# A change to a kernel

A Trainium2 kernel in raw Bass. Each change is traced through the code before it is run; then its result is given, and at the end why.

## The inputs

From the reference program:

~~~python
D_MODEL = 1024
BATCH = 1
SEQ = 256
DEPTH = 1
HEAD_DIM = 64
FOX_HEADS = 8
NSA_HEADS = 8
NSA_KV_HEADS = 2
CMP_BLOCK = 32
CMP_STRIDE = 16
CMP_HIDDEN = 256
SLC_BLOCK = 64
SLC_TOPK = 16
WINDOW = 512
Q_BLOCK = 128
N_GROUPS = 4
EXPERTS_PER_GROUP = 4
N_EXPERTS = N_GROUPS * EXPERTS_PER_GROUP
TOP_K_IN_GROUP = 2
D_EXPERT = 512
RMS_EPS = 1e-6
NEG_INF = -1e30
FORCE_SCORE = 1e4
FOX_W = FOX_HEADS * HEAD_DIM
NSA_W = NSA_HEADS * HEAD_DIM
NSA_KV_W = NSA_KV_HEADS * HEAD_DIM
IN_COLS = (FOX_W, FOX_W, FOX_W, FOX_HEADS,
           NSA_W, NSA_KV_W, NSA_KV_W, NSA_KV_W, NSA_KV_W, NSA_KV_W, NSA_KV_W, 3 * NSA_HEADS,
           D_MODEL, D_MODEL)
D_IN = sum(IN_COLS)
DEPTH_2 = 2
EXPAND = 2
MIX_WIDTH = EXPAND * D_MODEL
HG_WIDTH = MIX_WIDTH // 2
HG_HEAD_DIM = 128
HG_HEADS = HG_WIDTH // HG_HEAD_DIM
HG_CHUNK = 64
ATT_WIDTH = MIX_WIDTH - HG_WIDTH
ATT_HEAD_DIM = 64
ATT_HEADS = ATT_WIDTH // ATT_HEAD_DIM
ATT_KV_HEADS = max(1, ATT_HEADS // 8)
WINDOW_2 = 128
def setup_inputs(seed=0):
    out = dict(first_inputs(seed))
    for name, value in second_inputs(seed + 1).items():
        if name != "x":
            out[name + "_2"] = value
    return out
def setup_inputs(seed=0):
    import zlib
    import numpy as np
    out = dict(_drawn_inputs(seed))
    spreads = {}
    factors = {'norm_mix_g': 3.344,
     'fox_q_g': 8.0,
     'fox_k_g': 8.0,
     'nsa_q_g': 8.0,
     'nsa_k_g': 8.0,
     'cmp_k_pos': 3.819,
     'b_group': 22.898,
     'b_router': 30.946,
     'lb_param_2': 50.584,
     'sinks_2': 21.055,
     'cmp_v_pos': 5.132,
     'norm_ffn_g': 3.996,
     'g_pre_2': 4.814,
     'g_post_2': 7.105,
     'g_head_2': 7.11}
    for name, (base, spread) in spreads.items():
        noise = np.random.default_rng([zlib.crc32(name.encode()), seed]).standard_normal(out[name].shape)
        drawn = base * np.exp(spread * noise) if base else spread * noise
        out[name] = jnp.asarray(drawn.astype(out[name].dtype))
    for name, factor in factors.items():
        out[name] = (out[name] * factor).astype(out[name].dtype)
    return out
~~~

## The kernel

This version passes the check below. Parts that the changes do not touch are left out, as marked.

~~~python
from contextlib import ExitStack
import numpy as np
import concourse.bass as bass
from concourse import mybir
# ... lines 5 to 10 stand in the diff
S = 256
TT = S // P
D = 1024
KT = D // P
HD = 64
PAIRS = 4
EPS = 1e-6
NEG = -1e30
# ... lines 19 to 23 left out
SWA_PAIRS = 8
LB_FLOOR = 1e-20
# ... lines 26 to 31 stand in the diff
N_PANELS = PN_L2 + LAYERS * L2_PANELS
Z5 = 288
PRM = {}
# ... lines 35 to 39 left out
    _n += _w
PRM_W = _n
# ... lines 42 to 51 stand in the diff
    def __init__(self, sem, scope, off, back=0):
        self.sem, self.scope, self.off, self.back = sem, scope, off, back
    def prev(self):
        return Token(self.sem, self.scope, self.off, 1)
class Later:
    def __init__(self):
        self.token = None
# ... lines 59 to 63 left out
class Program:
# ... lines 65 to 73 left out
    def op(self, eng, fn, waits=()):
        token = self.count(eng, 1)
        self.scope.items.setdefault(eng, []).append((fn, list(waits), eng, 1))
        return token
    def dma(self, eng, fn, sem, waits=()):
        if sem not in self.sems:
            self.sems[sem] = self.ctx.enter_context(self.nc.semaphore("dma_" + sem))
        token = self.count(sem, 16)
        self.scope.items.setdefault(eng, []).append((fn, list(waits), sem, 16))
# ... lines 83 to 157 left out
    def emit_if(self, eng, item, known):
# ... lines 159 to 161 left out
        own = [sem for sem, by in item.count.items() if by and (sem == eng or (eng == "sp" and sem.startswith("slot")))]
# ... lines 163 to 172 left out
        return any(self.uses(x, eng) if isinstance(x, Scope) else True for x in scope.items.get(eng, []))
def build(nc, panels, x_in, prm_in, lay_in, post_in, c0_in, c1_in, c2_in, out):
    ctx = ExitStack()
    with ctx:
        def sb(name, cols, dt=F32, parts=P):
            return ctx.enter_context(nc.sbuf_tensor(name, [parts, cols], dt))
        p = Program(nc, ctx)
# ... lines 180 to 186 stand in the diff
        zin = sb("zin", TT * ZB)
# ... lines 188 to 201 stand in the diff
        free = {b: [] for b in range(8)}
        def bank_waits(*bs):
            return [t for b in bs for t in free[b]]
        def tt(out_, a, b, op, waits=(), eng="dve"):
            f = V if eng == "dve" else G
            return p.op(eng, lambda *i: f.tensor_tensor(out_, a, b, op), waits)
        def ts(out_, a, s1, s2, op0, op1, waits=(), eng="dve"):
# ... lines 209 to 212 left out
        def stt(out_, a, s1, b, op0, op1, waits=()):
            return p.op("dve", lambda *i: V.scalar_tensor_tensor(out_, a, s1, b, op0, op1), waits)
        def red(out_, a, op, waits=()):
            return p.op("dve", lambda *i: V.tensor_reduce(out_, a, AX, op), waits)
        def copy(out_, a, waits=(), eng="dve"):
            if eng == "act":
                return p.op("act", lambda *i: A.activation(out_, a, ACT.Copy), waits)
            f = V if eng == "dve" else G
            return p.op(eng, lambda *i: f.tensor_copy(out_, a), waits)
        def act(out_, a, func, waits=(), **kw):
            return p.op("act", lambda *i: A.activation(out_, a, func, **kw), waits)
        def memz(ap, waits=(), eng="pool"):
            f = V if eng == "dve" else G
            return p.op(eng, lambda *i: f.memset(ap, 0.0), waits)
        def mms(triples, waits=()):
            def run(*i):
                for o, l, r, s0, s1 in triples:
                    last = T.matmul(o, l, r, start=s0, stop=s1)
                return last
            return p.op("pe", run, waits)
        def transposes(pairs, waits=()):
# ... lines 234 to 238 left out
        def bc(ap, n):
            return ap.unsqueeze(len(ap.shape)).to_broadcast(list(ap.shape) + [n])
        def prmc(name, a=0, b=None):
            lo, hi = PRM[name]
            return prm[:, lo + a:(hi if b is None else lo + b)]
        slot_ap = [ring[:, s * PANEL:(s + 1) * PANEL] for s in range(RING)]
        slot_free = [[] for _ in range(RING)]
        pos = [0]
        def load_panel(index):
            s = pos[0] % RING
            pos[0] += 1
            dst = slot_ap[s]
            t = p.dma("sp", lambda *i: nc.sync.dma_start(
                dst, panels[index(*i)] if callable(index) else panels[index]), f"slot{s}", slot_free[s])
            return dst, t, s
        def k512(ap):
            return ap.rearrange("p (k n) -> p k n", k=8)
        def k1024(ap):
            return ap.rearrange("p (k n) -> p k n", k=4)
        def fm(ap, k):
# ... lines 259 to 265 stand in the diff
            for g in list(between):
                if next(g, "end") == "end":
                    between.remove(g)
# ... lines 269 to 293 stand in the diff
            t = ts(out_, ss, 1.0 / n, EPS, ALU.mult, ALU.add, waits)
# ... lines 295 to 299 left out
        def norm_transpose(src_tokens, gain, dst_waits):
            ss, rs = stat[:, 0:2], stat[:, 2:4]
            t1 = [act(scr[:, a * D:(a + 1) * D], x3[:, a, :], ACT.Square, [*src_tokens, *dst_waits],
                      accum_out=ss[:, a:a + 1]) for a in range(TT)]
            t2 = rstd(rs, ss, D, t1)
            t3 = [ts(scr[:, a * D:(a + 1) * D], x3[:, a, :], rs[:, a:a + 1], None, ALU.mult, None, [t2, t1[a]])
                  for a in range(TT)]
            outs = []
            for b in range(4):
                q = 4 + b
# ... lines 310 to 319 stand in the diff
        t_prm = p.dma("act", lambda *i: A.dma_start(prm[:, :], prm_in), "prm")
# ... lines 321 to 326 left out
        def c1(name):
            return cst[:, C1[name][0]:C1[name][1]]
# ... lines 329 to 351 stand in the diff
            ss = stat[:, 32:32 + n].rearrange("p (a h) -> p a h", a=TT)
            t = tt(sq, view, view, ALU.mult, waits)
            t = red(ss, sq, ALU.add, [t])
            t = rstd(ss, ss, HD, [t])
# ... lines 356 to 363 stand in the diff
                t1 = transposes([(ps[:, b + i, f * S + a * P:f * S + (a + 1) * P],
                                  z3[:, a, col + (2 * i + f) * P:col + (2 * i + f + 1) * P], P)
                                 for f in range(2) for a in range(TT)], [*waits, *bank_waits(b + i)])
                t2 = ts(buf[:, i * 512:(i + 1) * 512], ps[:, b + i, :], gain, HD ** -0.5, ALU.mult, ALU.mult, [t1])
# ... lines 368 to 370 left out
        def k_side(dst, col, npair, gain, b, t):
            outs = []
            per = min(npair, 2)
            for i in range((npair + 1) // 2):
                t1 = transposes([(ps[:, b + i, f * S + a * P:f * S + (a + 1) * P],
                                  z3[:, a, col + (2 * i + f) * P:col + (2 * i + f + 1) * P], P)
                                 for f in range(per) for a in range(TT)], [t, *bank_waits(b + i)])
                for e in range(2):
                    rows = slice(e * HD, (e + 1) * HD)
                    d4 = dst[rows, 2 * i * 512:(2 * i + per) * 512].rearrange("p (f e t) -> p f e t", f=per, e=2)
                    t2 = ts(d4[:, :, e, :], ps[rows, b + i, 0:per * S].rearrange("p (f t) -> p f t", f=per),
# ... lines 382 to 386 left out
        ntri = c1("ntri")
# ... lines 388 to 394 stand in the diff
            k2 = k.rearrange("p (e t) -> p e t", e=2)
# ... lines 396 to 407 left out
            t = mms(m, [*waits, *bank_waits(2, 3)])
            sc = s_buf[:, j * 768:(j + 1) * 768]
            old = s_users[j]
            if forget:
                ts_ = []
                for a, lo, n in ((1, 0, S), (0, 512, P)):
                    for e in range(2):
# ... lines 415 to 420 stand in the diff
            b0 = 192 + 32 * j
# ... lines 422 to 424 left out
            m0 = red(mx[:, 0:2], sc[:, 512:768].rearrange("p (e t) -> p e t", e=2), ALU.max, ts_)
            if sink is not None:
                mx2 = mx.rearrange("p (a e) -> p a e", a=2)
                sk = sink.unsqueeze(1).to_broadcast([P, 2, 2])
                m0 = tt(mx2, mx2, sk, ALU.max, [m0, m1])
                x1 = tt(ex.rearrange("p (a e) -> p a e", a=2), sk, mx2, ALU.subtract, [m0])
            t = ts(ng_, mx, -1.0, None, ALU.mult, None, [m0, m1])
            last = []
# ... lines 433 to 445 left out
        def turn(job):
            j = job["j"]
            sc = s_buf[:, j * 768:(j + 1) * 768]
            t = transposes([(bank(4, 2)[:, i * P:(i + 1) * P], sc[:, i * P:(i + 1) * P], P) for i in range(6)],
                           [*job["probs"], *bank_waits(4, 5)])
# ... lines 451 to 454 left out
        def values(job, v, waits, evac):
# ... lines 456 to 464 left out
            t = mms(m, [job["pt"], *waits, *bank_waits(b)])
            pt_users[j] = [t]
            free[b] = evac(o, job["rec_ap"].rearrange("p (a e) -> p a e", a=2), [t, job["rec"]])
        t_fox = []
        fox = {}
        def fox_evac(pr):
            def evac(o, rec, w):
                e = tt(z3[:, :, ZFQ + pr * P:ZFQ + (pr + 1) * P].rearrange("p a (e d) -> p a e d", e=2), o,
                       bc(rec, HD), ALU.mult, w)
                t_fox.append(e)
                return [e]
            return evac
        jobs = []
        for pr in range(PAIRS):
            jobs.append((
                lambda pr=pr: scores(lambda a: buf_a[:, pr * S + a * P:pr * S + (a + 1) * P],
                                     fox_k[:, pr * 512:(pr + 1) * 512], fox["sides"], c1("causal"),
                                     forget=(2 * pr,)),
# ... lines 483 to 485 left out
        nsa = {"first": [], "last": []}
        def nsa_dst(r):
            return z3[:, :, ZNQ + r * P:ZNQ + (r + 1) * P].rearrange("p a (e d) -> p a e d", e=2)
# ... lines 489 to 495 stand in the diff
                    nsa["first"].append(e2)
                else:
                    e2 = tt(tmp, o, bc(f, HD), ALU.mult, [e1, *nsa["last"][-1:]])
                    nsa["last"].append(tt(nsa_dst(r), nsa_dst(r), tmp, ALU.add, [e2, *nsa["first"]]))
                return [e2]
            return evac
        for branch, kk, zv in ((1, slc_k, ZVS), (2, win_k, ZVW)):
# ... lines 503 to 509 stand in the diff
        def pipeline(jobs):
# ... lines 511 to 519 left out
        kv2 = buf_c[:, 0:1024].rearrange("p (c g t) -> p c g t", c=2, g=2)
# ... lines 521 to 527 stand in the diff
            cp = []
            for c in range(2):
                zc = (ZKC, ZVC)[c]
                t = transposes([(ps[:, 7, a * P:(a + 1) * P], z3[:, a, zc:zc + P], P) for a in range(TT)],
                               [*done_z[4], *bank_waits(7)])
# ... lines 533 to 551 left out
            for c in range(2):
                w, ready, s = load_panel(PN_CMP + c)
                w1 = w.rearrange("p (m n) -> p m n", m=16)
                t = mms([(ps[0:64, 7, 0:256], blk[c][:, m, :, :].rearrange("p g n -> p (g n)"), w1[:, m, :],
                          m == 0, m == 15) for m in range(16)], [ready, *bt[c], *bank_waits(7)])
# ... lines 557 to 582 left out
            t1 = transposes([(ps[0:64, 7, 0:64], kcn, 64)], [t1, *bank_waits(7)])
# ... lines 584 to 587 left out
            t = mms([(ps[:, 7, (a * 4 + r) * 64:(a * 4 + r + 1) * 64], buf_b[:, r * S + a * P:r * S + (a + 1) * P],
                      kc_bd, True, True) for a in range(TT) for r in range(PAIRS)], [*t_kc, *bank_waits(7)])
# ... lines 590 to 605 left out
            for a in range(TT):
                t = transposes([(ps[0:64, 7, r * P:(r + 1) * P], sc[:, (a * 4 + r) * 64:(a * 4 + r + 1) * 64], P)
                                for r in range(PAIRS)], [t_pc, *bank_waits(7)])
# ... lines 609 to 611 left out
                yield
# ... lines 613 to 624 stand in the diff
            tq = head_norm(heads(ZFQ, 8), 8, done_z[0])
# ... lines 626 to 636 left out
            t1 = ts(lx, lx, 0.0, None, ALU.min, None, [t])
# ... lines 638 to 642 left out
            t = mms([(ps[:, 6, 0:8], ntri[:, 0:P], lf2[:, 0:8], True, True),
                     (ps[:, 6, 8:16], ntri[:, P:2 * P], lf2[:, 0:8], True, False),
                     (ps[:, 6, 8:16], ntri[:, 0:P], lf2[:, 8:16], False, True)], [t_lf, *bank_waits(6)])
# ... lines 646 to 652 left out
        def nsa_sides():
# ... lines 654 to 657 left out
            ts_ = head_norm(heads(ZKS, 2), 2, done_z[4])
# ... lines 659 to 663 left out
        def block1_between():
            yield from fox_sides()
# ... lines 666 to 678 stand in the diff
        for n in range(4):
            def to_gate(b, src, t, n=n):
# ... lines 681 to 731 stand in the diff
            e = tt(xs, xs, ps[:, 4 + b, :], ALU.add, [t])
            free[4 + b] = [e]
# ... lines 734 to 741 stand in the diff
            return stat[:, at[0] - n:at[0]]
# ... lines 743 to 745 left out
        free[0] = [t]
# ... lines 747 to 754 left out
        first = c1("first").unsqueeze(1).to_broadcast([P, TT, 4])
# ... lines 756 to 797 left out
        t1 = ts(over, ps[:, 1, 8:12], -1.0, -float(P), ALU.mult, ALU.add, [t])
        free[1] = [t1]
        t1 = ts(over, over, 0.0, None, ALU.max, None, [t1])
        most = small(1)
        t1 = red(most, over, ALU.max, [t1])
# ... lines 803 to 817 left out
        def moe(chunk, waits):
# ... lines 819 to 914 left out
            for a in range(TT):
                for h in range(2):
                    b = 2 * a + h
                    t = mms([(ps[:, b, :], selT[:, g * S + a * P:g * S + (a + 1) * P],
                              rows_out[:, g * D + h * 512:g * D + (h + 1) * 512], g == 0, g == 3)
                             for g in range(4)], [e4, e5, *t_selT, *bank_waits(b)])
# ... lines 921 to 925 left out
        t_x2 = moe(0, t_x1)
        keep = pos[0]
        p.begin_if(flag[0:1, 0:1], [t_flag])
        t_x2 = moe(1, t_x2)
# ... lines 930 to 947 left out
        t_l3 = tt(kf_l, e_l, fl_l, ALU.subtract, [t_l2])
# ... lines 949 to 958 stand in the diff
        for s in range(RING):
            slot_free[s] = [*slots_pre[s], carry_slot[s]]
        x_old = [*t_x2, *carry_x]
# ... lines 962 to 988 stand in the diff
            u1, u2 = (x.rearrange("p (a h d) -> p a h d", a=TT, h=n) for x in (t1, t2))
# ... lines 990 to 1003 left out
        swa = {"out": []}
        def swa_evac(r):
            def evac(o, rec, w):
                e = tt(zb3[:, :, ZQA + r * P:ZQA + (r + 1) * P].rearrange("p a (e d) -> p a e d", e=2), o,
                       bc(rec, HD), ALU.mult, w)
                swa["out"].append(e)
                return [e]
            return evac
        def sliding():
            yield
            t_qT = []
            for a in range(TT):
                for i in range(2):
                    b = 4 + 2 * a + i
                    t = transposes([(ps[:, b, r * P:(r + 1) * P], scr[:, a * D + (4 * i + r) * P:a * D + (4 * i + r + 1) * P], P)
                                    for r in range(4)], [*t_rq, *bank_waits(b)])
# ... lines 1020 to 1035 left out
        Q, K, FG = gates[:, 0:2048], gates[:, 2048:4096], buf_d[:, :]
# ... lines 1037 to 1039 left out
        for j in range(2):
            def q_evac(b, src, t, j=j):
# ... lines 1042 to 1045 left out
            def f_evac(b, src, t, j=j):
# ... lines 1047 to 1050 left out
                for i in range(2):
                    r = slice(c + i * S, c + (i + 1) * S)
                    t_f.setdefault(j, []).append(ts(FG[:, r], FG[:, r], one_m[:, h + i:h + i + 1],
                                                    floor_[:, h + i:h + i + 1], ALU.mult, ALU.add, [e1]))
# ... lines 1055 to 1062 stand in the diff
            return Q[:, j * 1024:(j + 1) * 1024]
        def k_of(j):
# ... lines 1065 to 1067 left out
        def level(j, lv):
            r, q, k, f = rec_[j], q_of(j), k_of(j), FG[:, j * 1024:(j + 1) * 1024]
            b = 2 + 2 * j
            t = mms([(ps[:, b + n // 4, (n % 4) * P:(n % 4 + 1) * P], k[:, n * P:(n + 1) * P],
                      q[:, n * P:(n + 1) * P], True, True) for n in range(8)],
                    [*r["q"], *r["k"], *bank_waits(b, b + 1)])
# ... lines 1074 to 1092 left out
        def cross(j):
            b = 2 + j
            t = mms([(ps[:, b, h * P:(h + 1) * P], k_of(j)[:, h * S:h * S + P], q_of(j)[:, h * S + P:(h + 1) * S],
                      True, True) for h in range(4)], [*rec_[j]["q"], *rec_[j]["k"], *bank_waits(b)])
# ... lines 1097 to 1099 left out
        def hgrn_values(j):
            m0, m1 = [], []
# ... lines 1102 to 1109 left out
            t = mms(m0 + m1, [rec_[j]["cross"], *rec_[j]["am"], *t_i, *bank_waits(b, b + 1)])
            for a in range(TT):
                e = act(zb3[:, a, ZI + j * 512:ZI + (j + 1) * 512], ps[:, b + a, :], ACT.Copy, [t])
# ... lines 1113 to 1128 stand in the diff
                for j in range(2):
                    level(j, lv)
# ... lines 1131 to 1144 left out
            t = red(ss, sq, ALU.add, [t])
            t = rstd(ss, ss, P, [t])
# ... lines 1147 to 1180 stand in the diff
              for b in range(4)]
        t2 = red(sst, ssb.rearrange("p (a h) -> p a h", a=TT), ALU.add, t1)
        t2 = rstd(rst, sst, D, [t2])
        t_x3 = []
        for b in range(4):
            a, h = b // 2, b % 2
            tmp = scr[:, b * 512:(b + 1) * 512]
            xs = x_tok[:, b * 512:(b + 1) * 512]
            e = stt(tmp, ps[:, 4 + b, :], rst[:, a:a + 1], post[:, h * 512:(h + 1) * 512], ALU.mult, ALU.mult,
                    [t2, t1[b], t_post])
# ... lines 1191 to 1196 stand in the diff
        t = p.dma("sp", lambda *i: nc.sync.dma_start(out.rearrange("o (a p) d -> p (o a) d", p=P), x3), "out", t_x3)
        p.fence("sp", [t])
        block = ctx.enter_context(nc.Block())
        @block.sync
        def _(_e):
            p.emit("sp")
        @block.tensor
        def _(_e):
            p.emit("pe")
        @block.vector
        def _(_e):
            p.emit("dve")
        @block.scalar
        def _(_e):
            p.emit("act")
# ... lines 1212 to 1217 stand in the diff
    ident = np.eye(P, dtype=f)
    ntri = -(s <= np.arange(S)[None, :]).astype(f)
    def by_query(fn):
        k2, k1 = np.arange(S)[None, :], np.arange(P)[None, :]
# ... lines 1222 to 1230 stand in the diff
        dist = (s + a * P) - (n * 16 + 31)
        ok = (dist >= 0) & (n < N_CMP)
        for r in range(PAIRS):
            for g in range(2):
# ... lines 1235 to 1241 stand in the diff
    t = np.arange(P)[None, :]
# ... lines 1243 to 1250 left out
def lay_out(x):
# ... lines 1252 to 1254 left out
    fq, fk, fv, ff, nq, kc, vc, ks, vs, kw, vw, ng, ga, gb = np.split(w, cuts, axis=1)
    nq = nq.reshape(D, 2, 4, HD).transpose(0, 2, 1, 3).reshape(D, 512)
    ng = ng.reshape(D, 2, 4, 3).transpose(0, 3, 2, 1).reshape(D, 24)
    mixed = np.concatenate([kw, vw, ff, ng, np.zeros((D, 512 - Z5), w.dtype)], 1)
    def cols(m):
        n = m.shape[1] // 512
        return list(m.reshape(KT, P, n, 512).transpose(2, 1, 0, 3).reshape(n, P, PANEL))
# ... lines 1262 to 1273 stand in the diff
    for l in range(LAYERS):
        w2 = g["w_in_2"][l]
# ... lines 1276 to 1282 stand in the diff
        pan += rows(wo[1024:].reshape(2, 8, HD, D).transpose(1, 0, 2, 3).reshape(1024, D))
# ... lines 1284 to 1321 left out
~~~

## The check

Each version is built for the chip and then run in the instruction-level simulator with its race detector on. The run must end, and the outputs must be finite and agree with the reference within bounds. A version can fail by a data race, a semaphore race, a deadlock, NaN or inf, wrong values, a read of memory that it has not written, or a refusal by the build. The simulator fills memory that was never written with NaN and refuses most reads of bytes that still belong to an earlier tile.

## Change 1, to the kernel above

~~~diff
--- before.py
+++ after.py
@@ -5,6 +5,7 @@
 from concourse.alu_op_type import AluOpType as ALU
 ACT = mybir.ActivationFunctionType
 F32 = mybir.dt.float32
+F32R = mybir.dt.float32r
 U32 = mybir.dt.uint32
 AX = mybir.AxisListType.X
 P = 128
@@ -26,6 +27,8 @@
 LEVELS = 8
 RING = 3
 PANEL = 4096
+PIECE = 512
+PIECES = 5
 PN_Z, PN_GATE, PN_CMP, PN_FOX_UP, PN_NSA_UP, PN_OUT, PN_MOE = 0, 6, 10, 12, 13, 14, 16
 PN_L2 = PN_MOE + 3 * N_EXP
 L2_PANELS = 17
@@ -42,10 +45,10 @@
 PL = {"g_pre": (0, 8), "g_head": (8, 136), "sinks": (136, 152)}
 PL_IN = 152
 PL_W = PL_IN + 3 * 8
-ZB = 4352
-C1 = {"ntri": (0, 256), "causal": (256, 1024), "alibi": (1024, 4096), "cmp": (4096, 4608), "any": (4608, 4610),
-      "first": (4610, 4614), "slot": (4614, 4742)}
-C1_W = 4742
+ZB = 3328
+C1 = {"ntri": (0, 256), "causal": (256, 1024), "dist": (1024, 1792), "cmp": (1792, 2304), "any": (2304, 2306),
+      "first": (2306, 2310), "slot": (2310, 2438)}
+C1_W = 2438
 C2 = {"band": (0, 768), "cos": (768, 832), "sin": (832, 896), "level": (896, 896 + LEVELS * P)}
 C2_W = 896 + LEVELS * P
 class Token:
@@ -180,7 +183,10 @@
         V, A, T, G = nc.vector, nc.scalar, nc.tensor, nc.gpsimd
         ring = sb("ring", RING * PANEL)
         x_tok = sb("x_tok", TT * D)
-        hT = sb("hT", KT * S)
+        op_hi = sb("op_hi", KT * S, F32R)
+        op_lo = sb("op_lo", KT * S, F32R)
+        w_hi = sb("w_hi", PIECES * PIECE, F32R)
+        w_lo = sb("w_lo", PIECES * PIECE, F32R)
         ident = sb("ident", P)
         prm = sb("prm", PRM_W)
         cst = sb("cst", max(C1_W, C2_W))
@@ -188,14 +194,13 @@
         gates = sb("gates", 16 * S)
         buf_a = sb("buf_a", 1024)
         buf_b = sb("buf_b", 1024)
-        keys = sb("keys", 3072)
+        keys = sb("keys", 2560)
         buf_c = sb("buf_c", 2048)
         buf_d = sb("buf_d", 2048)
         s_buf = sb("s_buf", 2 * 768)
         pt_buf = sb("pt_buf", 2 * 768)
         scr = sb("scr", 2048)
         stat = sb("stat", 1024)
-        s_extra = sb("s_extra", 1024)
         ps = ctx.enter_context(nc.psum_tensor("ps", [P, 8, 512], F32))
         def bank(b, n=1):
             return ps[:, b, :] if n == 1 else ps[:, b:b + n, :].rearrange("p a b -> p (a b)")
@@ -259,7 +264,7 @@
             return ap.rearrange("p (k t) -> p k t", k=k)
         def tm(ap):
             return ap.rearrange("p (a n) -> p a n", a=TT)
-        hT3 = fm(hT[:, :], KT)
+        hi3, lo3 = fm(op_hi[:, :], KT), fm(op_lo[:, :], KT)
         x3 = tm(x_tok[:, :])
         between = []
         def fill():
@@ -269,25 +274,77 @@
         def fill_all():
             while between:
                 fill()
-        def proj_token(panel, n, waits, evac):
-            w, ready, s = panel
+        def split(hi, lo, src, waits, scale=None):
+            if scale is None:
+                t1 = act(hi, src, ACT.Copy, waits)
+                t2 = tt(lo, src, hi.bitcast(F32), ALU.subtract, [t1, *waits])
+            else:
+                t1 = act(hi, src, ACT.Copy, waits, scale=scale)
+                t2 = stt(lo, src, scale, hi.bitcast(F32), ALU.mult, ALU.subtract, [t1, *waits])
+            return [t1, t2]
+        def three(o, l, r, start, stop):
+            return [(o, l[0], r[0], start, False), (o, l[0], r[1], False, False), (o, l[1], r[0], False, stop)]
+        def operand(lo_col, n):
+            return op_hi[:, lo_col:lo_col + n], op_lo[:, lo_col:lo_col + n]
+        plan = []
+        current = []
+        parts = []
+        piece_free = [[] for _ in range(PIECES)]
+        n_piece = [0]
+        def ahead(n):
+            while len(parts) < n and (current or plan):
+                if not current:
+                    index, cols = plan.pop(0)
+                    w, ready, s = load_panel(index)
+                    if cols == PIECE:
+                        views = [w[:, i * PIECE:(i + 1) * PIECE] for i in range(PANEL // PIECE)]
+                    else:
+                        views = [k512(w)[:, k, 0:cols] for k in range(KT)]
+                    current.extend((v, ready, s, cols) for v in views)
+                v, ready, s, cols = current.pop(0)
+                b = n_piece[0] % PIECES
+                n_piece[0] += 1
+                hi, lo = (x[:, b * PIECE:b * PIECE + cols] for x in (w_hi, w_lo))
+                done = split(hi, lo, v, [ready, *piece_free[b]])
+                slot_free[s] = done[1:]
+                parts.append((hi, lo, done, b))
+        def take():
+            ahead(PIECES)
+            two = [parts.pop(0), parts.pop(0)]
+            def used(t):
+                for x in two:
+                    piece_free[x[3]] = [t]
+            return [(x[0], x[1]) for x in two], [t for x in two for t in x[2]], used
+        def proj_token(n, waits, evac):
             toks = []
-            for a in range(TT):
-                t = mms([(ps[:, a, 0:n], hT3[:, k, a * P:(a + 1) * P], k512(w)[:, k, 0:n], k == 0, k == KT - 1)
-                         for k in range(KT)], [ready, *waits, *bank_waits(a)])
-                free[a] = evac(a, ps[:, a, 0:n], t)
-                toks.append(t)
-                slot_free[s] = [t]
-                fill()
+            for i in range(KT // 2):
+                w, ready, used = take()
+                for a in range(TT):
+                    m = []
+                    for j in range(2):
+                        k = 2 * i + j
+                        x = (hi3[:, k, a * P:(a + 1) * P], lo3[:, k, a * P:(a + 1) * P])
+                        m += three(ps[:, a, 0:n], x, w[j], k == 0, k == KT - 1)
+                    t = mms(m, [*ready, *waits, *(bank_waits(a) if i == 0 else [])])
+                    if i == KT // 2 - 1:
+                        free[a] = evac(a, ps[:, a, 0:n], t)
+                        toks.append(t)
+                used(t)
+                if i % 2:
+                    fill()
             return toks
-        def proj_feature(panel, waits, evac):
-            w, ready, s = panel
+        def proj_feature(waits, evac):
             for b in range(2):
-                t = mms([(ps[:, b, f * S:(f + 1) * S], k512(w)[:, k, (2 * b + f) * P:(2 * b + f + 1) * P],
-                          hT3[:, k, :], k == 0, k == KT - 1) for f in range(2) for k in range(KT)],
-                        [ready, *waits, *bank_waits(b)])
+                for f in range(2):
+                    w, ready, used = take()
+                    m = []
+                    for k in range(KT):
+                        c = slice(k % 4 * P, (k % 4 + 1) * P)
+                        w_k = tuple(x[:, c] for x in w[k // 4])
+                        m += three(ps[:, b, f * S:(f + 1) * S], w_k, (hi3[:, k, :], lo3[:, k, :]), k == 0, k == KT - 1)
+                    t = mms(m, [*ready, *waits, *(bank_waits(b) if f == 0 else [])])
+                    used(t)
                 free[b] = evac(b, ps[:, b, :], t)
-                slot_free[s] = [t]
                 fill()
             return t
         def rstd(out_, ss, n, waits):
@@ -310,10 +367,11 @@
                 t = transposes([(ps[:, q, f * S + a * P:f * S + (a + 1) * P],
                                  scr[:, a * D + (2 * b + f) * P:a * D + (2 * b + f + 1) * P], P)
                                 for f in range(2) for a in range(TT)], [*t3, *bank_waits(q)])
-                t = tt(hT3[:, 2 * b:2 * b + 2, :], ps[:, q, :].rearrange("p (f t) -> p f t", f=2),
-                       bc(gain[:, 2 * b:2 * b + 2], S), ALU.mult, [t, *dst_waits])
-                free[q] = [t]
-                outs.append(t)
+                for f in range(2):
+                    k = 2 * b + f
+                    outs += split(hi3[:, k, :], lo3[:, k, :], ps[:, q, f * S:(f + 1) * S], [t, *dst_waits],
+                                  gain[:, k:k + 1])
+                free[q] = outs[-2:]
             return outs
         t_x = p.dma("act", lambda *i: A.dma_start(x3, x_in.rearrange("o (a p) d -> p (o a) d", p=P)), "x")
         t_id = p.dma("act", lambda *i: A.dma_start(ident[:, :], c0_in), "ident")
@@ -329,23 +387,25 @@
         def c2(name):
             return cst[:, C2[name][0]:C2[name][1]]
         fox_k = keys[:, 0:2048]
-        slc_k = keys[:, 2048:2560]
-        win_k = keys[:, 2560:3072]
-        t_zk = memz(keys[:, :])
+        win_k = keys[:, 2048:2560]
+        slc_k = zin[:, TT * 2848:TT * 2848 + 512]
+        memz(keys[:, :])
+        t_zk = memz(slc_k)
         p.fence("pe", [t_id])
         p.fence("dve", [t_prm])
+        plan += [(i, PIECE if i != 2 else Z5) for i in range(PN_CMP)]
         t_h = norm_transpose([t_x], prmc("g_mix"), [])
         z3 = zin[:, 0:TT * 2848].rearrange("p (a n) -> p a n", a=TT)
         ZFQ, ZFK, ZFV, ZNQ, ZKC, ZVC, ZKS, ZVS, ZKW, ZVW, ZFF, ZNG = (
             0, 512, 1024, 1536, 2048, 2176, 2304, 2432, 2560, 2688, 2816, 2824)
         done_z = {}
-        def z_panel(n, at_):
+        def z_panel(n):
             cols = 512 if n < 5 else Z5
             def to_z(a, src, t, n=n, cols=cols):
                 e = copy(z3[:, a, n * 512:n * 512 + cols], src, [t], "act" if a == 0 else "dve")
                 done_z.setdefault(n, []).append(e)
                 return [e]
-            proj_token(load_panel(at_), cols, t_h, to_z)
+            proj_token(cols, t_h, to_z)
         def head_norm(view, heads, waits):
             n = TT * heads
             sq = scr[:, 0:n * HD].rearrange("p (a h d) -> p a h d", a=TT, h=heads)
@@ -356,8 +416,6 @@
             return tt(view, view, bc(ss, HD), ALU.mult, [t])
         def heads(col, n):
             return z3[:, :, col:col + n * HD].rearrange("p a (h d) -> p a h d", h=n)
-        def transpose_pair(dst, src, b, waits):
-            pass
         def q_side(col, buf, gain, b, waits):
             outs = []
             for i in range(2):
@@ -388,7 +446,7 @@
         cq = stat[:, 112:128].rearrange("p (a h) -> p a h", a=TT)
         o_tok = {}
         job_no = [0]
-        def scores(q, k, waits, bias, forget=None, sink=None):
+        def scores(q, k, waits, bias, forget=None, sink=None, slopes=None):
             j = job_no[0] % 2
             job_no[0] += 1
             job = {"j": j}
@@ -415,6 +473,9 @@
                         r = slice(lo + e * n, lo + (e + 1) * n)
                         ts_.append(stt(sc[:, r], bank(2, 2)[:, r], cq[:, a, forget[0] + e:forget[0] + e + 1],
                                        bias[:, r], ALU.add, ALU.add, [t, fox["cum"], *old]))
+            elif slopes:
+                ts_ = [stt(sc[:, lo:lo + n], bias[:, lo:lo + n], slopes[e], bank(2, 2)[:, lo:lo + n], ALU.mult,
+                           ALU.add, [t, *old]) for e, lo, n in ((0, 0, S), (1, S, S), (0, 512, P), (1, 640, P))]
             else:
                 ts_ = [tt(sc, bank(2, 2)[:, 0:768], bias, ALU.add, [t, *old])]
             free[2] = free[3] = [ts_[-1]]
@@ -489,7 +550,7 @@
         def nsa_evac(r, branch):
             def evac(o, rec, w):
                 f = stat[:, 256 + 8 * branch:260 + 8 * branch].rearrange("p (a e) -> p a e", a=2)
-                tmp = s_extra[:, 0:256].rearrange("p (a e d) -> p a e d", a=2, e=2)
+                tmp = buf_c[:, 1216:1472].rearrange("p (a e d) -> p a e d", a=2, e=2)
                 e1 = tt(f, rec, nsa["gates"][:, :, branch, 2 * r:2 * r + 2], ALU.mult, [*w, nsa["t_gates"]])
                 if branch == 1:
                     e2 = tt(nsa_dst(r), o, bc(f, HD), ALU.mult, [e1])
@@ -503,7 +564,7 @@
             for r in range(PAIRS):
                 jobs.append((
                     lambda r=r, kk=kk: scores(lambda a: buf_b[:, r * S + a * P:r * S + (a + 1) * P], kk,
-                                                     nsa["sides"], c1("alibi")[:, r * 768:(r + 1) * 768]),
+                                             nsa["sides"], c1("dist"), slopes=[slope(e, r) for e in range(2)]),
                     lambda job, r=r, zv=zv, branch=branch: values(
                         job, lambda kt, e: z3[:, kt, zv + e * HD:zv + (e + 1) * HD],
                         [*done_z[4], *done_z[5]], nsa_evac(r, branch))))
@@ -521,7 +582,7 @@
         blk = [buf_d[:, c * 1024:(c + 1) * 1024].rearrange("p (m g n) -> p m g n", m=16, g=2) for c in range(2)]
         kc_bd = buf_c[:, 1024:1088]
         vc_bd = buf_c[0:64, 1088:1216]
-        tmp_n = s_extra[:, :]
+        tmp_n = buf_c[:, 1472:1984]
         def compression():
             t_blk0 = memz(buf_d[:, :], t_fox)
             t_z = memz(buf_c[:, 1024:1216])
@@ -613,12 +674,12 @@
             for a in range(TT):
                 t = mms([(ps[:, 7, r * P:(r + 1) * P], pct[:, (a * 4 + r) * P:(a * 4 + r + 1) * P], vc_bd, True, True)
                          for r in range(PAIRS)], [*t_p, *t_vc, *bank_waits(7)])
-                e = tt(tmp_n[:, 512:1024].rearrange("p (h d) -> p h d", h=8),
+                e = tt(tmp_n.rearrange("p (h d) -> p h d", h=8),
                        ps[:, 7, :].rearrange("p (h d) -> p h d", h=8), bc(fc3[:, a, :], HD), ALU.mult,
                        [t, t_fc, *nsa["last"][-1:]])
                 free[7] = [e]
                 dst = z3[:, a, ZNQ:ZNQ + 512]
-                e = tt(dst, dst, tmp_n[:, 512:1024], ALU.add, [e, *nsa["first"]])
+                e = tt(dst, dst, tmp_n, ALU.add, [e, *nsa["first"]])
                 nsa["last"].append(e)
                 yield
         def fox_sides():
@@ -666,13 +727,13 @@
             yield from pipeline(jobs[:PAIRS])
             between.append(compression())
             yield from pipeline(jobs[PAIRS:])
-        z_panel(0, 0)
-        z_panel(1, 1)
-        z_panel(5, 2)
+        z_panel(0)
+        z_panel(1)
+        z_panel(5)
         between.append(block1_between())
-        z_panel(2, 3)
-        z_panel(3, 4)
-        z_panel(4, 5)
+        z_panel(2)
+        z_panel(3)
+        z_panel(4)
         between.append(nsa_sides())
         g3 = fm(gates[:, :], 16)
         t_gate = {}
@@ -681,51 +742,64 @@
                 e = act(gates[:, (4 * n + 2 * b) * S:(4 * n + 2 * b + 2) * S], src, ACT.Sigmoid, [t])
                 t_gate.setdefault(n // 2, []).append(e)
                 return [e]
-            proj_feature(load_panel(PN_GATE + n), [], to_gate)
-        def turn_512(dst, col, waits, b):
+            proj_feature([], to_gate)
+        def turn_512(at_, col, waits, b):
             outs = []
             for i in range(2):
                 t1 = transposes([(ps[:, b + i, f * S + a * P:f * S + (a + 1) * P],
                                   z3[:, a, col + (2 * i + f) * P:col + (2 * i + f + 1) * P], P)
                                  for f in range(2) for a in range(TT)], [*waits, *bank_waits(b + i)])
-                t2 = copy(dst[:, i * 512:(i + 1) * 512], ps[:, b + i, :], [t1], "act" if i else "dve")
-                free[b + i] = [t2]
-                outs.append(t2)
+                t2 = split(*operand(at_ + i * 512, 512), ps[:, b + i, :], [t1])
+                free[b + i] = t2
+                outs += t2
             return outs
-        def up(panel, src, waits, which):
-            w, ready, s = panel
-            outs = []
+        def up(at_, waits, which):
+            outs, mixed, products = [], [], []
             for i in range(4):
                 b = i % 2
-                t = mms([(ps[:, b, f * S:(f + 1) * S], k1024(w)[:, k, (2 * i + f) * P:(2 * i + f + 1) * P],
-                          src[:, k * S:(k + 1) * S], k == 0, k == 3) for f in range(2) for k in range(4)],
-                        [ready, *waits, *bank_waits(b)])
-                m0 = hT[:, 2 * i * S:(2 * i + 2) * S]
-                g0 = gates[:, (8 * which + 2 * i) * S:(8 * which + 2 * i + 2) * S]
-                tmp = s_extra[:, (i % 2) * 512:(i % 2) * 512 + 512] if which else m0
-                e = tt(tmp, ps[:, b, :], g0, ALU.mult, [t, *t_gate[which], *outs[-2:-1]])
+                w, ready, used = take()
+                m = []
+                for f in range(2):
+                    for k in range(4):
+                        m += three(ps[:, b, f * S:(f + 1) * S], tuple(x[:, k * P:(k + 1) * P] for x in w[f]),
+                                   operand(at_ + k * S, S), k == 0, k == 3)
+                t = mms(m, [*ready, *waits, *bank_waits(b)])
+                used(t)
+                products.append(t)
+                g = [gates[:, (8 * n + 2 * i) * S:(8 * n + 2 * i + 2) * S] for n in range(2)]
+                e = tt(g[which], ps[:, b, :], g[which], ALU.mult, [t, *t_gate[which]])
                 free[b] = [e]
                 if which:
-                    e = tt(m0, m0, tmp, ALU.add, [e])
+                    e = tt(g[0], g[0], g[1], ALU.add, [e, t_up0[i]])
+                    mixed.append((g[0], e))
                 outs.append(e)
-                slot_free[s] = [t]
+                if which and i < 2:
+                    outs += split(*operand(i * 512, 512), g[0], [e])
                 fill()
+            if which:
+                for i in (2, 3):
+                    outs += split(*operand(i * 512, 512), mixed[i][0], [mixed[i][1], products[-1]])
             return outs
         while len(t_fox) < PAIRS:
             fill()
-        up(load_panel(PN_FOX_UP), buf_a, turn_512(buf_a, ZFQ, t_fox, 0), 0)
+        plan += [(PN_FOX_UP, PIECE), (PN_NSA_UP, PIECE), (PN_OUT, PIECE), (PN_OUT + 1, PIECE)]
+        t_up0 = up(0, turn_512(0, ZFQ, t_fox, 0), 0)
         fill_all()
-        t_mix = up(load_panel(PN_NSA_UP), buf_b, turn_512(buf_b, ZNQ, nsa["last"], 0), 1)
-        def down(panels_, lhs, waits, b0, nk):
-            for n, load in enumerate(panels_):
-                w, ready, s = load()
-                t = mms([(ps[:, b0 + 2 * a + h, :], lhs(4 * n + k, a), k1024(w)[:, k, h * 512:(h + 1) * 512],
-                          n == 0 and k == 0, n == len(panels_) - 1 and k == 3)
-                         for k in range(4) for a in range(TT) for h in range(2)],
-                        [ready, *waits, *(bank_waits(*range(b0, b0 + 4)) if n == 0 else [])])
-                slot_free[s] = [t]
+        t_mix = up(1024, turn_512(1024, ZNQ, nsa["last"], 0), 1)
+        def out_product(waits, first, last):
+            for k in range(KT):
+                w, ready, used = take()
+                m = []
+                for h in range(2):
+                    for a in range(TT):
+                        x = (hi3[:, k, a * P:(a + 1) * P], lo3[:, k, a * P:(a + 1) * P])
+                        m += three(ps[:, 4 + 2 * a + h, :], x, w[h], first and k == 0, last and k == KT - 1)
+                t = mms(m, [*ready, *waits, *(bank_waits(4, 5, 6, 7) if first and k == 0 else [])])
+                used(t)
+                if k % 2:
+                    fill()
             return t
-        t = down([lambda: load_panel(PN_OUT), lambda: load_panel(PN_OUT + 1)], lambda k, a: hT3[:, k, a * P:(a + 1) * P], t_mix, 4, 8)
+        t = out_product(t_mix, True, True)
         t_x1 = []
         for b in range(4):
             xs = x_tok[:, b * 512:(b + 1) * 512]
@@ -734,8 +808,9 @@
             t_x1.append(e)
         t_h = norm_transpose(t_x1, prmc("g_ffn"), [])
         wr = prmc("w_route").rearrange("p (k n) -> p k n", k=KT)
-        t = mms([(ps[:, 0, a * 20:(a + 1) * 20], hT3[:, k, a * P:(a + 1) * P], wr[:, k, :], k == 0, k == KT - 1)
-                 for a in range(TT) for k in range(KT)], [*t_h, *bank_waits(0)])
+        t = mms([(ps[:, 0, a * 20:(a + 1) * 20], x[:, k, a * P:(a + 1) * P].bitcast(F32), wr[:, k, :],
+                  k == 0 and x is hi3, k == KT - 1 and x is lo3)
+                 for a in range(TT) for x in (hi3, lo3) for k in range(KT)], [*t_h, *bank_waits(0)])
         at = [384]
         def small(n):
             at[0] += n
@@ -949,10 +1024,12 @@
         cur = stat[:, 800:800 + PL_W]
         post = keys[:, 1024:2048]
         zb3 = zin[:, :].rearrange("p (a n) -> p a n", a=TT)
-        ZI, ZZ, ZQA, ZKA, ZVA, ZZA = 0, 1024, 2048, 3072, 3200, 3328
+        ZI, ZZ, ZQA, ZKA, ZVA = 0, 1024, 2048, 3072, 3200
+        za3 = tm(scr[:, :])
         level_mask = c2("level").bitcast(U32).rearrange("p (l t) -> p l t", l=LEVELS)
         slots_pre = [list(x) for x in slot_free]
         carry_slot = [Later() for _ in range(RING)]
+        carry_w = Later()
         carry_x = [Later() for _ in range(4)]
         p.begin_loop(LAYERS)
         pos[0] = 0
@@ -962,27 +1039,26 @@
         for b in range(8):
             free[b] = []
         s_users[0], s_users[1], pt_users[0], pt_users[1] = [], [], [], []
+        plan += [(lambda l, n=n: l * L2_PANELS + (PN_L2 + n), PIECE if n != 2 else 256) for n in range(L2_PANELS)]
+        for b in range(PIECES):
+            piece_free[b] = [*t_x2, carry_w]
+        ahead(3)
         t_cur = p.op("dve", lambda l: V.tensor_copy(cur, lay[:, bass.ds(l * PL_W, PL_W)]),
                      [*x_old, t_l1, t_l2, t_l3])
         t_post = p.dma("act", lambda l: A.dma_start(post, post_in[l].partition_broadcast(P)), "post", x_old)
         t_A0 = memz(buf_c[:, :], x_old, "dve")
         t_h = norm_transpose([*x_old, t_cur], cur[:, 0:8], [])
-        nxt_panel = [0]
-        def layer_panel():
-            n = nxt_panel[0]
-            nxt_panel[0] += 1
-            return load_panel(lambda l: l * L2_PANELS + (PN_L2 + n))
-        def token_panel(col, n, func=None):
+        def token_panel(dst3, col, n, func=None):
             got = []
             def evac(a, src, t):
-                dst = zb3[:, a, col:col + n]
+                dst = dst3[:, a, col:col + n]
                 e = act(dst, src, func, [t]) if func is not None else copy(dst, src, [t], "act" if a else "dve")
                 got.append(e)
                 return [e]
-            proj_token(layer_panel(), n, t_h, evac)
+            proj_token(n, t_h, evac)
             return got
-        t_qa = token_panel(ZQA, 512) + token_panel(ZQA + 512, 512)
-        t_kva = token_panel(ZKA, 256)
+        t_qa = token_panel(zb3, ZQA, 512) + token_panel(zb3, ZQA + 512, 512)
+        t_kva = token_panel(zb3, ZKA, 256)
         def rope(col, n, dst, t1, t2, waits):
             half = HD // 2
             v = zb3[:, :, col:col + n * HD].rearrange("p a (h d) -> p a h d", h=n)
@@ -1055,8 +1131,8 @@
                     t_k.setdefault(j, []).append(ts(K[:, r], K[:, r], one_m[:, h + i:h + i + 1],
                                                     kf[:, h + i:h + i + 1], ALU.mult, ALU.add, [e2]))
                 return [e2]
-            proj_feature(layer_panel(), t_h, q_evac)
-            proj_feature(layer_panel(), t_h, f_evac)
+            proj_feature(t_h, q_evac)
+            proj_feature(t_h, f_evac)
         rec_ = [{"q": t_q[j], "k": t_k[j], "tot": FG[:, j * 1024:(j + 1) * 1024], "t_tot": t_f[j], "am": [t_A0]}
                 for j in range(2)]
         def q_of(j):
@@ -1113,16 +1189,15 @@
                 free[b + a] = [e]
                 hg["out"].append(e)
         hg = {"out": []}
-        def turn_half(dst, col, waits):
+        def turn_half(col, waits):
             outs = []
-            for i in range(4):
-                b = i
+            for b in range(4):
                 t = transposes([(ps[:, b, f * S + a * P:f * S + (a + 1) * P],
-                                 zb3[:, a, col + (2 * i + f) * P:col + (2 * i + f + 1) * P], P)
+                                 zb3[:, a, col + (2 * b + f) * P:col + (2 * b + f + 1) * P], P)
                                 for f in range(2) for a in range(TT)], [*waits, *bank_waits(b)])
-                e = copy(dst[:, i * 512:(i + 1) * 512], ps[:, b, :], [t], "act" if i % 2 else "dve")
-                free[b] = [e]
-                outs.append(e)
+                e = split(*operand(b * 512, 512), ps[:, b, :], [t])
+                free[b] = e
+                outs += e
             return outs
         def hgrn():
             for lv in range(LEVELS):
@@ -1147,34 +1222,18 @@
             t = tt(oh, oh, bc(ss, P), ALU.mult, [t])
             t = tt(oh, oh, zh, ALU.mult, [t, t_gz])
             hg["normed"] = t
-            for _ in range(3):
-                yield
-            hg["oT"] = turn_half(Q, ZI, [t])
             yield
-        t_za = token_panel(ZZA, 512, ACT.Silu) + token_panel(ZZA + 512, 512, ACT.Silu)
+        t_za = token_panel(za3, 0, 512, ACT.Silu) + token_panel(za3, 512, 512, ACT.Silu)
         while len(swa["out"]) < SWA_PAIRS:
             fill()
         oa = zb3[:, :, ZQA:ZQA + 1024]
-        t_oa = tt(oa, oa, zb3[:, :, ZZA:ZZA + 1024], ALU.mult, [*swa["out"], *t_za], "pool")
+        t_oa = tt(oa, oa, za3, ALU.mult, [*swa["out"], *t_za], "pool")
         between.append(hgrn())
-        t_i = token_panel(ZI, 512) + token_panel(ZI + 512, 512)
-        t_zh = token_panel(ZZ, 512, ACT.Silu) + token_panel(ZZ + 512, 512, ACT.Silu)
-        t_oaT = turn_half(scr, ZQA, [t_oa])
-        bank_waits_y = bank_waits(4, 5, 6, 7)
-        def out_part(src, waits, first, last):
-            for n in range(2):
-                w, ready, s = layer_panel()
-                for k in range(4):
-                    t = mms([(ps[:, 4 + 2 * a + h, :], src[:, (4 * n + k) * S + a * P:(4 * n + k) * S + (a + 1) * P],
-                              k1024(w)[:, k, h * 512:(h + 1) * 512], first and n == 0 and k == 0,
-                              last and n == 1 and k == 3) for a in range(TT) for h in range(2)],
-                            [ready, *waits, *(bank_waits_y if first else [])])
-                    slot_free[s] = [t]
-                    fill()
-            return t
-        out_part(scr, t_oaT, True, False)
+        t_i = token_panel(zb3, ZI, 512) + token_panel(zb3, ZI + 512, 512)
+        t_zh = token_panel(zb3, ZZ, 512, ACT.Silu) + token_panel(zb3, ZZ + 512, 512, ACT.Silu)
+        out_product(turn_half(ZQA, [t_oa]), True, False)
         fill_all()
-        t = out_part(Q, hg["oT"], False, True)
+        t = carry_w_now = out_product(turn_half(ZI, [hg["normed"]]), False, True)
         ssb = stat[:, 1008:1012]
         sst, rst = stat[:, 1012:1014], stat[:, 1014:1016]
         t1 = [act(scr[:, b * 512:(b + 1) * 512], ps[:, 4 + b, :], ACT.Square, [t], accum_out=ssb[:, b:b + 1])
@@ -1191,6 +1250,7 @@
             t_x3.append(tt(xs, xs, tmp, ALU.add, [e]))
         for s in range(RING):
             carry_slot[s].token = slot_free[s][0].prev()
+        carry_w.token = carry_w_now.prev()
         for b in range(4):
             carry_x[b].token = t_x3[b].prev()
         p.end_loop()
@@ -1212,6 +1272,8 @@
         @block.gpsimd
         def _(_e):
             p.emit("pool")
+def slope(g, r):
+    return 2.0 ** (-(g * PAIRS + r + 1))
 def shape_constants():
     f = np.float32
     s = np.arange(P)[:, None]
@@ -1222,9 +1284,7 @@
         return np.concatenate([fn(s + P, k2, 0), fn(s + P, k2, 1), fn(s, k1, 0), fn(s, k1, 1)], 1)
     causal = by_query(lambda q, k, e: np.where(k <= q, 0.0, NEG))
     band = by_query(lambda q, k, e: np.where((k <= q) & (q - k < 128), 0.0, NEG))
-    slope = lambda g, r: np.float32(2.0 ** (-(g * PAIRS + r + 1)))
-    alibi = np.concatenate([by_query(lambda q, k, e: np.where(k <= q, -slope(e, r) * (q - k), NEG))
-                            for r in range(PAIRS)], 1)
+    dist_ = by_query(lambda q, k, e: np.where(k <= q, k - q, NEG))
     n = np.arange(CMP_PAD)[None, :]
     cmp_, any_ = [], []
     for a in range(TT):
@@ -1235,7 +1295,7 @@
                 cmp_.append(np.where(ok, -slope(g, r) * dist, NEG))
         any_.append(ok.any(1, keepdims=True).astype(f))
     first = np.broadcast_to(np.array([4, 3, 2, 1], f), (P, 4))
-    c1 = np.concatenate([ntri, causal, alibi, *cmp_, *any_, first, np.broadcast_to(np.arange(P), (P, P))], 1).astype(f)
+    c1 = np.concatenate([ntri, causal, dist_, *cmp_, *any_, first, np.broadcast_to(np.arange(P), (P, P))], 1).astype(f)
     half = HD // 2
     freq = np.float32(10000.0) ** (-np.arange(half, dtype=f) / np.float32(half))
     ang = [((s + a * P).astype(f) * freq[None, :]).astype(f) for a in range(TT)]
@@ -1262,12 +1322,17 @@
     def rows(m):
         n = m.shape[0] // 512
         return list(m.reshape(n, 4, P, D).transpose(0, 2, 1, 3).reshape(n, P, PANEL))
+    def tiles(m):
+        n = m.shape[1] // 512
+        return list(m.reshape(KT, P, n, 4, P).transpose(2, 1, 3, 0, 4).reshape(n, P, PANEL))
+    def up_tiles(m):
+        return [m.reshape(4, P, 8, P).transpose(1, 2, 0, 3).reshape(P, PANEL)]
     pan = cols(fq) + cols(fk) + cols(mixed) + cols(fv) + cols(nq) + cols(np.concatenate([kc, vc, ks, vs], 1))
-    pan += cols(ga) + cols(gb)
+    pan += tiles(ga) + tiles(gb)
     for nme in ("cmp_k_w1", "cmp_v_w1"):
         pan.append(g[nme][0].reshape(16, P, 256).transpose(1, 0, 2).reshape(P, PANEL))
-    pan += rows(g["w_fox_up"][0])
-    pan += rows(g["w_nsa_up"][0].reshape(2, 4, HD, D).transpose(1, 0, 2, 3).reshape(512, D))
+    pan += up_tiles(g["w_fox_up"][0])
+    pan += up_tiles(g["w_nsa_up"][0].reshape(2, 4, HD, D).transpose(1, 0, 2, 3).reshape(512, D))
     pan += rows(g["w_out"][0])
     for e in range(N_EXP):
         pan += cols(g["w_gate"][0, e]) + cols(g["w_up"][0, e]) + rows(g["w_down"][0, e])
@@ -1276,7 +1341,7 @@
         qh, fh, ih, zh, qa, ka, va, za = np.split(w2, np.cumsum([1024, 1024, 1024, 1024, 1024, 128, 128]), axis=1)
         pair = lambda m: m.reshape(-1, 2, 8, HD).transpose(0, 2, 1, 3).reshape(-1, 1024)
         qa, za = pair(qa), pair(za)
-        qh, fh = cols(qh), cols(fh)
+        qh, fh = tiles(qh), tiles(fh)
         pan += cols(qa) + cols(np.concatenate([ka, va, np.zeros((D, 256), w2.dtype)], 1))
         pan += [qh[0], fh[0], qh[1], fh[1]] + cols(za) + cols(ih) + cols(zh)
         wo = g["w_out_2"][l]
~~~

### Trace

1. Hunks in order.
- `F32R`, `PIECE = 512`, `PIECES = 5` added.
- `ZB` 4352→3328; `alibi` (3072 columns) becomes `dist` (768); `C1_W` 2438.
- `hT` replaced by `op_hi`, `op_lo` (2048 each) and `w_hi`, `w_lo` (2560 each), all F32R.
- `keys` 3072→2560; `s_extra` removed.
- New `split`, `three`, `ahead`, `take`; `proj_token` and `proj_feature` rewritten (banks 0, 1).
- `norm_transpose` evacuates banks 4–7 through `split`.
- `slc_k` moves into `zin`; two `memz`; plan of panels 0–9.
- `scores` gains `slopes`; `tmp`, `tmp_n` move to `buf_c[:, 1216:1984]`.
- `turn_512`, `up`, `out_product` work on `op_hi`/`op_lo`; router matmul uses both parts.
- Layer loop: `za3` in `scr`, plan of 17 panels, `carry_w`, `turn_half` into `op_*`.
- Host: `slope`, `dist_`, `tiles`, `up_tiles`.

2. SBUF, in 4-byte columns. Added: 2048+2560+2560 = 7168. Removed: `zin` 2·1024 = 2048, `cst` 4742−2438 = 2304 (`C2_W` = 1920 is smaller), `keys` 512, `s_extra` 1024, total 5888. Net +1280 = 5 KiB. New sum: ring 12288, x_tok 2048, op 4096, w 5120, ident 128, cst 2438, zin 6656, gates 4096, buf_a/b 2048, keys 2560, buf_c/d 4096, s/pt 3072, scr 2048, stat 1024 = 51718 columns = 206872 bytes. About 212,800 bytes are usable, which leaves about 5,900 bytes (about 1,480 columns) for `prm` and any unprinted buffer. `PRM_W` is left out; `w_route` has 8×20 = 160 columns. Nothing printed shows an overflow.

3. Operands. `act` and `tt`/`stt` write F32R into SBUF and read `hi.bitcast(F32)`. Each DVE op has at most one PSUM input. `three` pairs F32R with F32R; the router pairs F32 with F32. The Trainium skill does not say whether ScalarE or VectorE may write float32r, so legality stays open and carries some risk.

4. Piece ring. The first `take` fills pieces 0–4 and pops 0, 1; `used(t)` sets their `piece_free`. The second adds n=5, 6 → pieces 0, 1, waiting on that matmul; it pops 2, 3. The third adds pieces 2, 3 and pops 4, 0. A new piece is always one already popped and marked. In `proj_token`, `used(t)` takes the a=1 group; matmuls complete in program order (the Trainium skill, TensorE: Matmul & The Clock Gate), so a=0 is covered.

5. Ring slots. `slot_free[s] = done[1:]` is the DVE subtract of the latest view, which waits on its ScalarE copy. `load_panel` for a new panel runs only when `current` is empty, so that slot's previous panel is wholly split. Compression's loads can come between; with `RING = 3` two of them take the two slots other than the current one. Each waits on its slot's recorded last reader.

6. Plan counts. First plan: 10 panels; six `z_panel` and four `proj_feature` calls take 8 views each. Order 0, 1, 5 matches plan entry 2 with `Z5`. Second plan: `up` 8+8, `out_product` 16 = 4 panels. Loop: 3+4+6 panels, plus two `out_product` of 2 panels = 17 = `L2_PANELS`. 136 pieces per trip is not a multiple of 5, but the body is traced once and every `piece_free` starts with `carry_w`, the last matmul of the previous trip. Layouts: `tiles` puts column tile c at 1024·c, two views per (b, f), k//4 picks the view; `up_tiles` gives view 2i+f with k in 128 columns; `rows` gives views 2k, 2k+1 as h. All agree.

7. PSUM banks inside `split`. Does ScalarE meet VectorE on one bank? In `turn_512` and `turn_half` one `split` covers a whole bank and `t2` waits on `t1`: ordered. In `norm_transpose` two splits share bank q:
`outs += split(hi3[:, k, :], lo3[:, k, :], ps[:, q, f * S:(f + 1) * S], [t, *dst_waits], gain[:, k:k + 1])`.
For b=0, q=4:
- ACT a0 reads `ps[:, 4, 0:256]`, waits `t`.
- DVE d0 reads `ps[:, 4, 0:256]`, waits a0, `t`.
- ACT a1 reads `ps[:, 4, 256:512]`, waits only `t` (`dst_waits` is `[]`).
- DVE d1 waits a1.
Nothing makes a1 wait on d0, and d0 does not wait on a1. Both become ready as a0 finishes, and both span all 128 partitions of bank 4. The Trainium skill, PSUM — Partial Sum Buffer, states that any two engines on one bank × quadrant collide, a ScalarE read against a VectorE read included, also at disjoint columns. The old code had one DVE `tt` per bank. This is an unordered PSUM bank conflict, at the first `norm_transpose([t_x], prmc("g_mix"), [])`, repeated for banks 5, 6, 7. `free[q] = outs[-2:]` (a1, d1) only guards the next writer.

8. `scale=gain` on ScalarE. The printed fence `p.fence("dve", [t_prm])` covers VectorE. a0 reads `prm` as scale, waiting on `t`, which follows `t3`, DVE ops behind that fence. The load is ordered transitively.

9. `memz(keys)` token dropped. `t_zk` is now the next Pool instruction, `memz(slc_k)`. The users of `t_zk` are left out. Each core serves its own partitions in both instructions in turn, so this is a lesser suspicion. `slc_k` spans 5696:6208 of 6656 columns, clear of `z3`.

10. `op_*` overwrites. `turn_512(0, …)` writes after a transpose queued behind the last gate matmuls on TensorE: covered. In `up(1024, …, 1)`, i<2 writes columns 0:1024, last read by `up(0)` matmuls before `t`; i=2, 3 wait on `products[-1]`. `turn_half(ZI)` writes after transposes queued behind the first `out_product`. Each rests on matmul completion order.

11. `za3` in `scr`. `act(dst, src, func, [t])` overwrites `scr`, which `sliding` transposes read. The write waits only on its matmul, so it is safe only if those transposes were emitted earlier through `fill()`. The four `proj_feature` calls give 8 fills first; where `sliding` joins `between` is left out.

12. `slopes`. Ranges (0,256), (256,256), (512,128), (640,128) match `by_query`. NEG·2⁻⁸ ≈ −4e27 stays finite and masks. `tmp` 1216:1472 and `tmp_n` 1472:1984 are clear of `kc_bd` and `vc_bd`. Router: start at hi k=0, stop at lo k=7, a=0 finishing before a=1 starts. `out_product` keeps one group per bank 4–7, with fills between; which banks `hgrn_values` uses is left out.

13. Weighing. Space and F32R legality would be met at the build, but no printed line shows a refusal. Counts, layouts and the piece ring close. The unordered ScalarE and VectorE reads of bank 4 in `norm_transpose` exist on every schedule and come before steps 9 and 11 matter. The forecast is a data race reported as a PSUM bank conflict, at the first normalisation.

Verdict before the run: it fails with a data race (chance of passing: 27 in 100).

### Result

The version failed with a data race.

~~~text
PsumBankConflict: PSUM bank conflict (core 0): DVE READ(ps) and the earlier Activation READ(ps) both use PSUM bank 4, partitions 0-31, and nothing orders them: the earlier instruction is Activation instruction #10 and engine DVE is only synchronized with Activation instructions through #9.
Prior Instruction I-6855 : ACT Activation out=[dt.float32r@op_hi_set+256:[[2048, 128], [1, 256]]] in=[dt.float32@ps_set+2304:[[4096, 128], [1, 256]], 0, dt.float32@prm_set+1:[[512, 128], [1, 1]], 0] func=ActivationFunctionType.Copy  update:S[done_act]++1
Current Instruction I-4379 : DVE TensorScalarPtr wait:S[done_pe]>=1 out=[dt.float32r@op_lo_set:[[2048, 128], [1, 256]]] in=[dt.float32@ps_set+2048:[[4096, 128], [1, 256]], dt.float32@prm_set:[[512, 128], [1, 1]], dt.float32@op_hi_set:[[2048, 128], [1, 256]]] op0=AluOpType.mult reverse0=False op1=AluOpType.subtract reverse1=False apply_transpose=False is_tensor_scalar_addr=False is_scalar_tensor_tensor=True is_tensor_tensor_scan=False negate_second_output=False  update:S[done_dve]++1
~~~

## Trying a fix

Step 7 found it: `ps_set+2304` is its a1, Activation instruction #10, writing `op_hi_set+256`; `ps_set+2048` is its d0, ordered only through #9. The second `split` on bank 4 must wait for the first. Other printed PSUM splits take whole banks.

~~~diff
--- before.py
+++ after.py
@@ -370,5 +370,5 @@
                 for f in range(2):
                     k = 2 * b + f
-                    outs += split(hi3[:, k, :], lo3[:, k, :], ps[:, q, f * S:(f + 1) * S], [t, *dst_waits],
+                    outs += split(hi3[:, k, :], lo3[:, k, :], ps[:, q, f * S:(f + 1) * S], [t, *dst_waits, *outs[4 * b:]],
                                   gain[:, k:k + 1])
                 free[q] = outs[-2:]
~~~

Each bank adds four tokens, so `outs[4 * b:]` is empty at f=0 and holds a0 and d0 at f=1. Then a0, d0, a1, d1 form a chain on banks 4 to 7, in all three normalisations. Every wait names an earlier token, so no deadlock or space cost follows. Left-out users of `scr`, `buf_c` and banks 0 and 1 during open accumulations may still hide a second fault, as may float32r accuracy. Chance of passing: 66 in 100.

The patched version passed the check.

The run confirms that the patched version passes, but not on a chip, where it was not run. The patch cures the fault: on each bank the second ScalarE copy now starts after the first VectorE `stt` has finished. It gives up the overlap of those two reads and keeps the rest of the change. "must wait for the first" is too strong: making d0 wait on a1 would also order the pair.

## Why change 1 failed

The rule is the one that step 7 cites from PSUM — Partial Sum Buffer: two engines may not access one bank × quadrant at once, a read against a read and disjoint columns included. In `norm_transpose` the original kernel read each bank with one VectorE `tt`, so no second engine read it then. On a chip (not run), that page says overlapping reads raise `PSUM_COLLISION` and mostly return wrong data.

The trace in hindsight. Step 7 decided it and holds.

The result settles steps 2 and 3 for the build: the buffers fit and the F32R writes were accepted. Step 2 lacked `PRM_W`. Steps 9, 11 and 12 rested on left-out lines: the users of `t_zk`, where `sliding` joins `between`, the banks of `hgrn_values`. The patched version keeps the code doubted in those three steps and the simulator accepted it; the chip was not run.

To carry over. When a change lets a further engine access a PSUM bank, list every read and write of that bank by TensorE, ScalarE and VectorE, and check that each two accesses from different engines on a common quadrant are ordered by waits, directly or through other instructions, even for two reads and for disjoint columns.
